# Tail of the per-layer-embedding stage: the last output tile reordered on TensorE, finished in column halves on VectorE, stored in three DMAs

A Trainium2 kernel in raw Bass, reviewed for correctness before it was run.

## The reference

~~~python
import math
import jax, jax.numpy as jnp
from jax import lax
import numpy as np
D_MODEL = 2048
BATCH = 1
SEQ = 256
DEPTH = 1
N_MIXERS = 3
EPS = 1e-6
PLE_DIM = 256
D_FF = -(-8 * D_MODEL // (3 * 256)) * 256
SB_HEAD_DIM = 128
SB_HEADS = D_MODEL // SB_HEAD_DIM
Q_BLOCK = 128
S5_GROUP = 16
S5_GROUPS = D_MODEL // S5_GROUP
S5_STATE = 64
S5_CHUNK = 128
ML_HEADS = 8
ML_QK_DIM = D_MODEL // ML_HEADS // 2
ML_V_DIM = D_MODEL // ML_HEADS
ML_NQK = ML_HEADS * ML_QK_DIM
ML_IN = 2 * ML_NQK + 2 * D_MODEL + 2 * ML_HEADS
ML_CHUNK = 128
N_SB = (DEPTH + 2) // N_MIXERS
N_S5 = (DEPTH + 1) // N_MIXERS
N_ML = DEPTH // N_MIXERS
kernel_name = "hybrid_sb_s5_mlstm_trunk"
def rms_norm(x, g):
    xf = x.astype(jnp.float32)
    y = xf * lax.rsqrt(jnp.mean(xf * xf, axis=-1, keepdims=True) + EPS)
    return (y * g.astype(jnp.float32)).astype(x.dtype)
def split_heads(t, n, d):
    b, l, _ = t.shape
    return t.reshape(b, l, n, d).transpose(0, 2, 1, 3)
def stick_breaking_attention(h, w_in, q_gain, k_gain, w_out):
    bsz, seq, _ = h.shape
    q, k, v = jnp.split(h @ w_in, 3, axis=-1)
    q = rms_norm(split_heads(q, SB_HEADS, SB_HEAD_DIM), q_gain).astype(jnp.float32)
    k = rms_norm(split_heads(k, SB_HEADS, SB_HEAD_DIM), k_gain).astype(jnp.float32)
    v = split_heads(v, SB_HEADS, SB_HEAD_DIM).astype(jnp.float32)
    q = q * (SB_HEAD_DIM ** -0.5)
    nb = seq // Q_BLOCK
    q_blocks = q.reshape(bsz, SB_HEADS, nb, Q_BLOCK, SB_HEAD_DIM).transpose(2, 0, 1, 3, 4)
    key_pos = jnp.arange(seq)
    def block(args):
        qb, b = args
        z = jnp.einsum('bhqd,bhkd->bhqk', qb, k)
        q_pos = b * Q_BLOCK + jnp.arange(Q_BLOCK)
        strict = key_pos[None, :] < q_pos[:, None]
        log_1m = jnp.where(strict, jax.nn.log_sigmoid(-z), 0.0)
        rest = lax.cumsum(log_1m, axis=3, reverse=True) - log_1m
        a = jnp.where(strict, jnp.exp(jax.nn.log_sigmoid(z) + rest), 0.0)
        return jnp.einsum('bhqk,bhkd->bhqd', a, v)
    o = lax.map(block, (q_blocks, jnp.arange(nb)))
    o = o.transpose(1, 0, 3, 2, 4).reshape(bsz, seq, D_MODEL).astype(h.dtype)
    return o @ w_out
def s5_layer(h, w_in, lam_re, lam_im, log_dt, b_re, b_im, c_re, c_im, d_skip, w_glu, w_out):
    bsz, seq, _ = h.shape
    f32 = jnp.float32
    u = (h @ w_in).astype(f32).reshape(bsz, seq, S5_GROUPS, S5_GROUP)
    dt = jnp.exp(log_dt.astype(f32))[:, None]
    lr, li = lam_re.astype(f32), lam_im.astype(f32)
    mag = jnp.exp(lr * dt)
    ar, ai = mag * jnp.cos(li * dt), mag * jnp.sin(li * dt)
    den = lr * lr + li * li
    cr = ((ar - 1.0) * lr + ai * li) / den
    ci = (ai * lr - (ar - 1.0) * li) / den
    br, bi = b_re.astype(f32), b_im.astype(f32)
    bbr = cr[..., None] * br - ci[..., None] * bi
    bbi = cr[..., None] * bi + ci[..., None] * br
    cre, cim, dsk = c_re.astype(f32), c_im.astype(f32), d_skip.astype(f32)
    nc = seq // S5_CHUNK
    u_c = u.reshape(bsz, nc, S5_CHUNK, S5_GROUPS, S5_GROUP).transpose(1, 2, 0, 3, 4)
    a_r = jnp.broadcast_to(ar, (S5_CHUNK, bsz, S5_GROUPS, S5_STATE))
    a_i = jnp.broadcast_to(ai, (S5_CHUNK, bsz, S5_GROUPS, S5_STATE))
    def combine(e1, e2):
        a1r, a1i, x1r, x1i = e1
        a2r, a2i, x2r, x2i = e2
        return (a2r * a1r - a2i * a1i, a2r * a1i + a2i * a1r,
                a2r * x1r - a2i * x1i + x2r, a2r * x1i + a2i * x1r + x2i)
    def chunk_step(carry, uc):
        sr, si = carry
        bur = jnp.einsum('gpc,tbgc->tbgp', bbr, uc)
        bui = jnp.einsum('gpc,tbgc->tbgp', bbi, uc)
        pr, pi, xr, xi = lax.associative_scan(combine, (a_r, a_i, bur, bui), axis=0)
        xr = xr + pr * sr - pi * si
        xi = xi + pr * si + pi * sr
        y = (jnp.einsum('gcp,tbgp->tbgc', cre, xr) - jnp.einsum('gcp,tbgp->tbgc', cim, xi)
             + dsk * uc)
        return (xr[-1], xi[-1]), y
    init = (jnp.zeros((bsz, S5_GROUPS, S5_STATE), f32), jnp.zeros((bsz, S5_GROUPS, S5_STATE), f32))
    _, y = lax.scan(chunk_step, init, u_c)
    y = y.transpose(2, 0, 1, 3, 4).reshape(bsz, seq, D_MODEL).astype(h.dtype)
    g = jax.nn.gelu(y)
    g = g * jax.nn.sigmoid(g @ w_glu)
    return g @ w_out
def mlstm_layer(h, w_in, gate_bias, head_gain, w_out):
    bsz, seq, _ = h.shape
    f32 = jnp.float32
    proj = h @ w_in
    q, k, v, o, gi = jnp.split(proj, [ML_NQK, 2 * ML_NQK, 2 * ML_NQK + D_MODEL, 2 * ML_NQK + 2 * D_MODEL], axis=-1)
    q = split_heads(q, ML_HEADS, ML_QK_DIM).astype(f32)
    k = split_heads(k, ML_HEADS, ML_QK_DIM).astype(f32) * (ML_QK_DIM ** -0.5)
    v = split_heads(v, ML_HEADS, ML_V_DIM).astype(f32)
    gates = gi.astype(f32) + gate_bias.astype(f32)
    i_pre = gates[..., :ML_HEADS].transpose(0, 2, 1)
    log_f = jax.nn.log_sigmoid(gates[..., ML_HEADS:]).transpose(0, 2, 1)
    nc = seq // ML_CHUNK
    def to_chunks(t):
        t = t.reshape(bsz, ML_HEADS, nc, ML_CHUNK, *t.shape[3:])
        return jnp.moveaxis(t, 2, 0)
    causal = jnp.tril(jnp.ones((ML_CHUNK, ML_CHUNK), dtype=bool))
    def step(carry, xs):
        c_st, n_st, m_st = carry
        qc, kc, vc, ic, fc = xs
        bcum = jnp.cumsum(fc, axis=-1)
        dmat = jnp.where(causal, bcum[..., :, None] - bcum[..., None, :] + ic[..., None, :], -jnp.inf)
        inter = bcum + m_st[..., None]
        m_row = jnp.maximum(jnp.max(dmat, axis=-1), inter)
        w = jnp.exp(dmat - m_row[..., None])
        w_inter = jnp.exp(inter - m_row)
        s = jnp.einsum('bhtd,bhsd->bhts', qc, kc) * w
        num = (jnp.einsum('bhts,bhsv->bhtv', s, vc)
               + w_inter[..., None] * jnp.einsum('bhtd,bhdv->bhtv', qc, c_st))
        den = jnp.sum(s, axis=-1) + w_inter * jnp.einsum('bhtd,bhd->bht', qc, n_st)
        h_t = num / jnp.maximum(jnp.abs(den), jnp.exp(-m_row))[..., None]
        b_last = bcum[..., -1]
        dec = b_last[..., None] - bcum + ic
        m_new = jnp.maximum(b_last + m_st, jnp.max(dec, axis=-1))
        wk = jnp.exp(dec - m_new[..., None])
        carry_scale = jnp.exp(b_last + m_st - m_new)
        c_new = carry_scale[..., None, None] * c_st + jnp.einsum('bhsd,bhsv->bhdv', kc * wk[..., None], vc)
        n_new = carry_scale[..., None] * n_st + jnp.einsum('bhs,bhsd->bhd', wk, kc)
        return (c_new, n_new, m_new), h_t
    init = (jnp.zeros((bsz, ML_HEADS, ML_QK_DIM, ML_V_DIM), f32),
            jnp.zeros((bsz, ML_HEADS, ML_QK_DIM), f32),
            jnp.zeros((bsz, ML_HEADS), f32))
    _, hs = lax.scan(step, init, (to_chunks(q), to_chunks(k), to_chunks(v), to_chunks(i_pre), to_chunks(log_f)))
    hs = jnp.moveaxis(hs, 0, 2).reshape(bsz, ML_HEADS, seq, ML_V_DIM).transpose(0, 2, 1, 3)
    hs = rms_norm(hs, head_gain).reshape(bsz, seq, D_MODEL).astype(h.dtype)
    hs = jax.nn.sigmoid(o) * hs
    return hs @ w_out
def swiglu(h, w_gate, w_up, w_down):
    return (jax.nn.silu(h @ w_gate) * (h @ w_up)) @ w_down
def setup_inputs(seed: int = 0) -> dict:
    key = jax.random.key(seed)
    ks = iter(jax.random.split(key, 40))
    def nrm(shape, scale):
        return jax.random.normal(next(ks), shape, jnp.float32) * scale
    D = D_MODEL
    G, P, GS = S5_GROUPS, S5_STATE, S5_GROUP
    n_idx = jnp.arange(P, dtype=jnp.float32)
    f_bias = jnp.linspace(3.0, 6.0, ML_HEADS, dtype=jnp.float32)
    return {
        "x": nrm((BATCH, SEQ, D), 1.0),
        "p": nrm((DEPTH, BATCH, SEQ, PLE_DIM), 1.0),
        "norm_mix": 1.0 + nrm((DEPTH, D), 0.02),
        "norm_ffn": 1.0 + nrm((DEPTH, D), 0.02),
        "sb_w_in": nrm((N_SB, D, 3 * D), D ** -0.5),
        "sb_q_gain": 1.0 + nrm((N_SB, SB_HEAD_DIM), 0.02),
        "sb_k_gain": 1.0 + nrm((N_SB, SB_HEAD_DIM), 0.02),
        "sb_w_out": nrm((N_SB, D, D), D ** -0.5),
        "s5_w_in": nrm((N_S5, D, D), D ** -0.5),
        "s5_lam_re": -0.5 * jnp.exp(nrm((N_S5, G, P), 0.05)),
        "s5_lam_im": math.pi * n_idx + nrm((N_S5, G, P), 0.05),
        "s5_log_dt": jax.random.uniform(next(ks), (N_S5, G), jnp.float32, math.log(1e-3), math.log(1e-1)),
        "s5_b_re": nrm((N_S5, G, P, GS), (2 * GS) ** -0.5),
        "s5_b_im": nrm((N_S5, G, P, GS), (2 * GS) ** -0.5),
        "s5_c_re": nrm((N_S5, G, GS, P), (2 * P) ** -0.5),
        "s5_c_im": nrm((N_S5, G, GS, P), (2 * P) ** -0.5),
        "s5_d": nrm((N_S5, G, GS), 1.0),
        "s5_w_glu": nrm((N_S5, D, D), D ** -0.5),
        "s5_w_out": nrm((N_S5, D, D), D ** -0.5),
        "ml_w_in": nrm((N_ML, D, ML_IN), D ** -0.5),
        "ml_gate_bias": jnp.concatenate([jnp.zeros((ML_HEADS,), jnp.float32), f_bias])[None, :] + nrm((N_ML, 2 * ML_HEADS), 0.1),
        "ml_head_gain": 1.0 + nrm((N_ML, ML_HEADS, ML_V_DIM), 0.02),
        "ml_w_out": nrm((N_ML, D, D), D ** -0.5),
        "ffn_w_gate": nrm((DEPTH, D, D_FF), D ** -0.5),
        "ffn_w_up": nrm((DEPTH, D, D_FF), D ** -0.5),
        "ffn_w_down": nrm((DEPTH, D_FF, D), D_FF ** -0.5),
        "ple_norm": 1.0 + nrm((DEPTH, D), 0.02),
        "ple_w_gate": nrm((DEPTH, D, D), D ** -0.5),
        "ple_w_proj": nrm((DEPTH, PLE_DIM, D), PLE_DIM ** -0.5),
    }
def reference(x, p, norm_mix, norm_ffn, sb_w_in, sb_q_gain, sb_k_gain, sb_w_out,
              s5_w_in, s5_lam_re, s5_lam_im, s5_log_dt, s5_b_re, s5_b_im, s5_c_re, s5_c_im,
              s5_d, s5_w_glu, s5_w_out, ml_w_in, ml_gate_bias, ml_head_gain, ml_w_out,
              ffn_w_gate, ffn_w_up, ffn_w_down, ple_norm, ple_w_gate, ple_w_proj):
    for i in range(DEPTH):
        kind, j = i % N_MIXERS, i // N_MIXERS
        hn = rms_norm(x, norm_mix[i])
        if kind == 0:
            y = stick_breaking_attention(hn, sb_w_in[j], sb_q_gain[j], sb_k_gain[j], sb_w_out[j])
        elif kind == 1:
            y = s5_layer(hn, s5_w_in[j], s5_lam_re[j], s5_lam_im[j], s5_log_dt[j], s5_b_re[j], s5_b_im[j],
                         s5_c_re[j], s5_c_im[j], s5_d[j], s5_w_glu[j], s5_w_out[j])
        else:
            y = mlstm_layer(hn, ml_w_in[j], ml_gate_bias[j], ml_head_gain[j], ml_w_out[j])
        x = x + y
        x = x + swiglu(rms_norm(x, norm_ffn[i]), ffn_w_gate[i], ffn_w_up[i], ffn_w_down[i])
        gate = jax.nn.sigmoid(rms_norm(x, ple_norm[i]) @ ple_w_gate[i])
        x = x + gate * (p[i] @ ple_w_proj[i])
    return x
_drawn_inputs = setup_inputs
def setup_inputs(seed=0):
    import zlib
    import numpy as np
    out = dict(_drawn_inputs(seed))
    spreads = {}
    factors = {'norm_mix': 4.145, 'norm_ffn': 4.869, 'sb_q_gain': 8.0, 'sb_k_gain': 8.0, 'ple_norm': 8.0}
    for name, (base, spread) in spreads.items():
        noise = np.random.default_rng([zlib.crc32(name.encode()), seed]).standard_normal(out[name].shape)
        drawn = base * np.exp(spread * noise) if base else spread * noise
        out[name] = __import__('jax').numpy.asarray(drawn.astype(out[name].dtype))
    for name, factor in factors.items():
        out[name] = (out[name] * factor).astype(out[name].dtype)
    return out
~~~

## The kernel before

This version passed the check below.

Parts that the change does not touch are left out, as marked.

~~~python
import itertools
from contextlib import ExitStack
import numpy as np
import concourse.bass as bass
from concourse import mybir
F32 = mybir.dt.float32
F32R = mybir.dt.float32r
ACT = mybir.ActivationFunctionType
ALU = mybir.AluOpType
AX_X = mybir.AxisListType.X
P = 128
NT = 512
WARM = 5, 1, 4, 2
SPLIT = 3
SQUARES = {2: (0,), 3: (1,), 4: (2,), 5: (3,), 6: (4, 5), 7: (6, 7)}
RING = 4
EPS = 1e-6
ROW = 512
MASKED = -1e30
def trunk(nc, x_in, p_in, g_mix, g_ffn, w_in, g_q, g_k, w_o, w_gate, w_up, w_down, g_ple, w_pg, w_pp, out):
    _, SEQ, D = x_in.shape
    TB = SEQ // P
    KD = D // P
    FF = w_gate.shape[1]
    KF = FF // P
    KP = w_pp.shape[0] // P
    HD = g_q.shape[1]
    HEADS = D // HD
    HG = NT // HD
    GROUPS = HEADS // HG
    XN = D // NT
    FN = FF // NT
    CB = NT // P
    assert TB == 2 and HD == P and D % NT == 0 and FF % NT == 0 and KP == 2 and KD == 16 and HG == 4
    D_UNITS = [[2 * i, 2 * i + 1] for i in range(KD // 2)]
    F_UNITS = [[2 * i, 2 * i + 1] for i in range(KF // 2)]
    G_UNITS = D_UNITS
    DU, FU, EU = len(D_UNITS), len(F_UNITS), len(G_UNITS) + 1
    AU = 3 * DU
    CU = 2 * DU
    B_HEAD = [(t, D_UNITS[u]) for t in range(2) for u in range(6)] + [(t, D_UNITS[u]) for t in range(2) for u in (6, 7)]
    BH = len(B_HEAD)
    B_END = [B_HEAD.index((t, D_UNITS[7])) for t in range(2)]
    assert all(n % RING == 0 for n in (AU, CU, XN * FU, XN * EU, BH, DU))
    A0 = 0
    B0 = A0 + GROUPS * AU
    B2 = B0 + BH
    C0 = B2 + (XN - 2) * DU
    D0 = C0 + FN * CU
    E0 = D0 + XN * FU
    TA, TBO = 0, 3 * GROUPS
    TC = TBO + XN
    TD = TC + 2 * FN
    TE = TD + XN
    A_P0, A_P1 = 0, 0
    B_P0, B_P1 = 2 * GROUPS, GROUPS
    C_P0, C_P1 = B_P0 + 2, B_P1 + 2
    D_P0 = C_P0 + FN
    E_P0, E_P1 = D_P0 + XN, C_P1 + FN
    X_ROUNDS = KD // 2 + 1
    B_LEFT = [(0, B_P0 + 1), (1, B_P1 + 1), (0, B_P0 + 2), (1, B_P1 + 2)]
    SETS0 = X_ROUNDS + 2 * GROUPS
    SETS0_T0, SETS0_T1 = (X_ROUNDS + 1) // 2 + 2 * GROUPS, X_ROUNDS // 2
    C_SET, E_SET = 0, 1
    LAST = XN - 1
    F_TURN, H_TURN, P_TURN = 0, LAST, LAST + FN
    A_EVERY, B_EVERY = 3, 2
    R_AT, W_AT = 3, 6
    Q_TURN, Q_UNITS, Q_HI, Q_LO = 13, 6, 20, 21
    Q = 32
    QN = P // Q
    QUADRANTS = list(itertools.product(range(QN), range(QN)))
    TURN_AT, TURN_UNITS = 2, 5
    TURN_HI, TURN_LO = TURN_AT + TURN_UNITS + 1, TURN_AT + TURN_UNITS + 2
    B_ADD, B_TURN, B_UNITS, B_HI, B_LO = (0, 5, 11), (1, 7, 13), 4, (5, 11, 17), (6, 12, 18)
    with ExitStack() as ctx:
        def sb(name, shape, dt=F32, where=ctx):
            return where.enter_context(nc.sbuf_tensor(name, shape, dt, align_bytes=32))
        def row(name, shape, dt=F32, where=ctx):
            return where.enter_context(nc.sbuf_tensor(name, shape, dt, align_bytes=ROW))
        def sem(name):
            return ctx.enter_context(nc.semaphore(name))
        x = row("x", [P, TB, D])
        xT = [row("xT_hi", [P, KD, SEQ], F32R), row("xT_lo", [P, KD, SEQ], F32R)]
        pT = [row("pT_hi", [P, KP, SEQ], F32R), row("pT_lo", [P, KP, SEQ], F32R)]
        raw = row("raw", [P, RING, 2, NT])
        w_parts = [row("w_hi", [P, RING, 2, NT], F32R), row("w_lo", [P, RING, 2, NT], F32R)]
        stage = row("stage", [P, TB, NT])
        ident = row("ident", [P, P])
        junk = sb("junk", [P, NT])
        gains = sb("gains", [P, 3 * KD + 2])
        MIX, FFN, PLE, QG, KG = 0, KD, 2 * KD, 3 * KD, 3 * KD + 1
        x_ssq = sb("x_ssq", [P, XN, TB])
        pair_sum = sb("pair_sum", [P, 2, TB])
        mean_sq = sb("mean_sq", [P, TB])
        newton = sb("newton", [P, TB * HG])
# ... lines 97 to 128 left out
        acc = [[ctx.enter_context(nc.psum_tensor(f"acc{i}{tb}", [P, NT], F32)) for tb in range(TB)] for i in range(2)]
        Z = ctx.enter_context(nc.psum_tensor("Z", [P, NT], F32))
        R = ctx.enter_context(nc.psum_tensor("R", [P, NT], F32))
        T = [ctx.enter_context(nc.psum_tensor(f"T{i}", [P, 2, SEQ], F32)) for i in range(2)]
        O = T[1]
# ... lines 134 to 160 left out
        side_ready = sem("side_ready")
        side_hi_ready = sem("side_hi_ready")
        side_lo_ready = sem("side_lo_ready")
        x_ssq_ready = sem("x_ssq_ready")
        rstd_ready = sem("rstd_ready")
        pool_step = sem("pool_step")
        squares_ready = sem("squares_ready")
        head_ssq_ready = sem("head_ssq_ready")
        head_ms_ready = sem("head_ms_ready")
        head_r_ready = sem("head_r_ready")
        z_ready = sem("z_ready")
        z_masked = sem("z_masked")
        act_step = sem("act_step")
        softplus_ready = sem("softplus_ready")
        z_free = sem("z_free")
        log_1m_ready = sem("log_1m_ready")
        neg_hi_ready = sem("neg_hi_ready")
        neg_lo_ready = sem("neg_lo_ready")
        rest_ready = sem("rest_ready")
        exponent_ready = sem("exponent_ready")
        weight_ready = sem("weight_ready")
        weight_hi_ready = sem("weight_hi_ready")
        weight_lo_ready = sem("weight_lo_ready")
        v_hi_ready = sem("v_hi_ready")
        o_ready = sem("o_ready")
        oT_hi_ready = sem("oT_hi_ready")
        oT_ready = sem("oT_ready")
        x_stored = sem("x_stored")
        sig_ready = sem("sig_ready")
        x_final = sem("x_final")
        out_done = sem("out_done")
        def left(eng, pair, tiles):
            for tb in range(TB):
                eng.wait_ge(acc_free[pair][tb], tiles)
        def rounds_of_set(k):
            return SETS0_T0 + k + 1, SETS0_T1 + k + 1
        def slot(u):
            return u % RING
        block = ctx.enter_context(nc.Block())
        @block.sync
        def _(sp):
            def load(U, u, blocks, columns):
                n = len(blocks)
                if not isinstance(U, int) or U >= RING:
                    sp.wait_ge(lo_ready, U - RING + 1)
                src = columns[blocks[0] * P:(blocks[0] + n) * P, :].rearrange("(k p) n -> p k n", p=P)
                sp.dma_start(raw[:, slot(u), 0:n, :], src).then_inc(landed[slot(u)], 16)
            def group(g, skip=0):
                for part in range(skip, 3):
                    columns = w_in[:, part * D:(part + 1) * D][:, bass.ts(g, NT)]
                    for u in range(DU):
                        load(A0 + g * AU + part * DU + u, part * DU + u, D_UNITS[u], columns)
            def load_x(r):
                columns = slice(2 * r * P, (2 * r + 2) * P)
                sp.dma_start(x[:, :, columns], x_in[0, :, columns].rearrange("(t p) n -> p t n", p=P)).then_inc(x_loaded[r], 16)
            def load_half(u, i, signal):
                block = D_UNITS[u][i]
                sp.dma_start(raw[:, slot(u), i, :], w_in[block * P:(block + 1) * P, 0:NT]).then_inc(signal, 16)
            def load_x_tile(t):
                for tb in range(TB):
                    sp.dma_start(x[:, tb, bass.ts(t, NT)], x_in[0, tb * P:(tb + 1) * P, bass.ts(t, NT)]).then_inc(x_loaded[2 * t + tb], 16)
            load_x(0)
            for u in range(DU):
# ... lines 224 to 237 left out
            for i, g in enumerate((g_q, g_k)):
                sp.dma_start(gain_rows[2 * KD + i:2 * KD + i + 1, :], g).then_inc(gains_loaded, 16)
            sp.dma_start(p_sb[:, :, :], p_in[0, 0].rearrange("(t p) n -> p t n", p=P)).then_inc(p_loaded, 16)
            group(0, skip=1)
            with nc.Fori(1, GROUPS, engines=[mybir.EngineType.SP], hint_back_edge=True) as g:
                group(g)
            for u, (t, blocks) in enumerate(B_HEAD):
                load(B0 + u, u, blocks, w_o[:, t * NT:(t + 1) * NT])
            with nc.Fori(0, XN - 2, engines=[mybir.EngineType.SP], hint_back_edge=True) as n:
                for u in range(DU):
                    load(B2 + n * DU + u, u, D_UNITS[u], w_o[:, 2 * NT:][:, bass.ts(n, NT)])
            with nc.Fori(0, FN, engines=[mybir.EngineType.SP], hint_back_edge=True) as j:
                for part, w in enumerate((w_gate, w_up)):
                    for u in range(DU):
                        load(C0 + j * CU + part * DU + u, u, D_UNITS[u], w[:, bass.ts(j, NT)])
            for n in range(XN):
                for u in range(FU):
                    load(D0 + n * FU + u, n * FU + u, F_UNITS[u], w_down[:, bass.ts(n, NT)])
            def load_gate(n):
                for u, blocks in enumerate(G_UNITS):
                    load(E0 + n * EU + u, n * EU + u, blocks, w_pg[:, bass.ts(n, NT)])
                load(E0 + n * EU + EU - 1, n * EU + EU - 1, list(range(KP)), w_pp[:, bass.ts(n, NT)])
            def store_out(n):
                for tb in range(TB):
                    sp.wait_ge(x_final, n * TB + tb + 1)
                    sp.dma_start(out[0, tb * P:(tb + 1) * P, :][:, bass.ts(n, NT)],
                                 x[:, tb, bass.ts(n, NT)]).then_inc(out_done, 16)
            load_gate(0)
            for n in range(1, XN):
                load_gate(n)
                store_out(n - 1)
            store_out(XN - 1)
            sp.wait_ge(out_done, 16 * XN * TB)
        @block.gpsimd
        def _(pool):
            HALF_MS = TB * HG
            pool.memset(ident[:, :], 0.0).then_inc(zeroed, 1)
            pool.wait_ge(zeroed, 1)
            pool.affine_select(out=ident[:, :], in_=ident[:, :], compare_op=ALU.not_equal, fill=1.0,
                               base=0, pattern=[[-1, P]], channel_multiplier=1).then_inc(consts_ready, 1)
            pool.memset(masks[:, 0:2, :], 1.0).then_inc(zeroed, 1)
            pool.memset(unseen[:, :, :], 0.0).then_inc(zeroed, 1)
            pool.memset(minus_half[:, :], -0.5).then_inc(zeroed, 1)
            pool.wait_ge(zeroed, 4)
            pool.affine_select(out=masks[:, 0, :], in_=masks[:, 0, :], compare_op=ALU.is_gt, fill=0.0,
                               base=0, pattern=[[-1, P]], channel_multiplier=1).then_inc(consts_ready, 1)
            pool.affine_select(out=unseen[:, :, :], in_=unseen[:, :, :], compare_op=ALU.is_gt, fill=MASKED,
                               base=0, pattern=[[0, 2], [1, P]], channel_multiplier=-1).then_inc(consts_ready, 1)
            def inverse_root(r, ms, n, step, scale=1.0, last=None):
                t = newton[:, 0:n]
                pool.wait_ge(pool_step, step)
                pool.tensor_tensor(r, ms, minus_half[:, 0:n], ALU.pow).then_inc(pool_step, 1)
                pool.wait_ge(pool_step, step + 1)
                pool.tensor_tensor(t, r, r, ALU.mult).then_inc(pool_step, 1)
                pool.wait_ge(pool_step, step + 2)
                pool.tensor_tensor(t, t, ms, ALU.mult).then_inc(pool_step, 1)
                pool.wait_ge(pool_step, step + 3)
                pool.tensor_scalar(t, t, -0.5 * scale, 1.5 * scale, ALU.mult, ALU.add).then_inc(pool_step, 1)
                pool.wait_ge(pool_step, step + 4)
                pool.tensor_tensor(r, r, t, ALU.mult).then_inc(pool_step if last is None else last, 1)
            NORM_STEPS = 8
            HEAD_STEPS = 5
            def norm(which, step):
                pool.wait_ge(x_ssq_ready, XN * TB * (which + 1))
                pool.tensor_tensor(pair_sum[:, :, :], x_ssq[:, 0:2, :], x_ssq[:, 2:4, :], ALU.add).then_inc(pool_step, 1)
                pool.wait_ge(pool_step, step + 1)
                pool.tensor_tensor(mean_sq[:, :], pair_sum[:, 0, :], pair_sum[:, 1, :], ALU.add).then_inc(pool_step, 1)
                pool.wait_ge(pool_step, step + 2)
                pool.tensor_scalar(mean_sq[:, :], mean_sq[:, :], 1.0 / D, EPS, ALU.mult, ALU.add).then_inc(pool_step, 1)
                inverse_root(rstd[:, :], mean_sq[:, :], TB, step + 3)
                pool.wait_ge(pool_step, step + 8)
                pool.tensor_tensor(rstd2[:, :], rstd[:, :], rstd[:, :], ALU.mult).then_inc(rstd_ready, 1)
            def head_norm(n, scale, step, pair_before, tiles_before):
                pool.wait_ge(head_ms_ready, TB * (n + 1))
                pool.tensor_scalar(head_ms[:, :], head_ms[:, :], EPS, 1.0, ALU.add, ALU.mult).then_inc(pool_step, 1)
                left(pool, pair_before, tiles_before)
                inverse_root(head_r[:, :], head_ms[:, :], HALF_MS, step + 1, scale, head_r_ready)
            def store_x(t, pair, tiles):
                left(pool, pair, tiles)
                pool.tensor_copy(x[:, :, bass.ts(t, NT)], stage[:, :, :]).then_inc(x_stored, 1)
            norm(0, 0)
            def head_norms(g):
# ... lines 320 to 331 left out
        def _(act):
# ... lines 333 to 335 left out
            def hi(U, u, n):
                act.wait_ge(landed[slot(u)], 16 * (U // RING + 1) if isinstance(U, int) else U * (16 // RING) + 16 - slot(u) * (16 // RING))
                if not isinstance(U, int) or U >= RING:
                    act.wait_ge(unit_used, U - RING + 1)
                act.activation(w_parts[0][:, slot(u), 0:n, :], raw[:, slot(u), 0:n, :], ACT.Copy).then_inc(hi_ready, 1)
            def turn_x(r):
                act.wait_ge(T_ready, r + 1)
                for k in range(2):
                    c = 2 * r + k
                    last = act.activation(xT[0][:, c, :], T[r % 2][:, k, :], ACT.Copy, scale=gains[:, MIX + c:MIX + c + 1])
                last.then_inc(turned_hi, 1)
            def square_input(i):
                t, tb = i // 2, i % 2
                for half in range(2):
                    act.wait_ge(x_loaded[2 * t + half], 16)
                act.wait_ge(x_ssq_ready, i)
                act.activation(junk[:, :], x[:, tb, t * NT:(t + 1) * NT], ACT.Square,
                               accum_out=x_ssq[:, t, tb:tb + 1]).then_inc(x_ssq_ready, 1)
            def first_units(u):
                if u == 0:
                    act.wait_ge(block_turned, 1)
                    act.activation(xT[0][:, 0, :], T[0][:, 0, :], ACT.Copy, scale=gains[:, MIX:MIX + 1]).then_inc(block_hi_ready, 1)
                else:
                    turn_x(u)
                act.wait_ge(half_landed[u], 16)
                act.activation(w_parts[0][:, slot(u), 0, :], raw[:, slot(u), 0, :], ACT.Copy).then_inc(half_hi_ready, 1)
                if u == 0:
                    act.wait_ge(T_ready, 1)
                    act.activation(xT[0][:, 1, :], R[:, 0:SEQ], ACT.Copy, scale=gains[:, MIX + 1:MIX + 2]).then_inc(turned_hi, 1)
                act.wait_ge(landed[slot(u)], 16)
                act.activation(w_parts[0][:, slot(u), 1, :], raw[:, slot(u), 1, :], ACT.Copy).then_inc(hi_ready, 1)
            def turn_tile(t, gain, k):
                for b in range(2):
                    act.wait_ge(T_ready, SETS0 + 2 * k + b + 1)
                    for i in range(2):
                        c = t * CB + 2 * b + i
                        last = act.activation(xT[0][:, bass.ds(c, 1), :].rearrange("p a s -> p (a s)"), T[b][:, i, :], ACT.Copy,
                                              scale=gains[:, bass.ds(gain + c, 1)])
                    last.then_inc(turned_hi, 1)
            def side_hi(k, t, gain):
                act.wait_ge(side_ready, k + 1)
                for i in range(CB):
                    c = t * CB + i
                    last = act.activation(xT[0][:, bass.ds(c, 1), :].rearrange("p a s -> p (a s)"), side[:, i, :], ACT.Copy,
                                          scale=gains[:, bass.ds(gain + c, 1)])
                last.then_inc(side_hi_ready, 1)
            def square_tile(t, pair, tiles, done):
                left(act, pair, tiles)
                for tb in range(TB):
                    act.wait_ge(x_ssq_ready, done * TB + tb)
                    act.activation(junk[:, :], stage[:, tb, :], ACT.Square,
                                   accum_out=x_ssq[:, bass.ds(t, 1), tb:tb + 1].rearrange("p a b -> p (a b)")).then_inc(x_ssq_ready, 1)
            def square_heads(U, tile, n, pair):
                act.wait_ge(head_ssq_ready, n)
                act.wait_ge(half_done, tile + 1)
                act.activation(squares[:, 0, :], acc[pair][0][:, :], ACT.Square)
                act.wait_ge(unit_used, U + 1)
                act.activation(squares[:, 1, :], acc[pair][1][:, :], ACT.Square).then_inc(squares_ready, 1)
            def turn_heads(to, gain, r, pair_of_heads):
                act.wait_ge(T_ready, X_ROUNDS + r + 1)
                act.activation(to[0][:, 2 * pair_of_heads:2 * pair_of_heads + 2, :], T[0][:, :, :], ACT.Copy,
                               scale=gains[:, gain:gain + 1]).then_inc(turned_hi, 1)
            def keep_v(g, U):
                for tb in range(TB):
                    if tb == 0:
                        act.wait_ge(half_done, 3 * g + 3)
                    else:
                        act.wait_ge(unit_used, U + 1)
                    act.activation(v[0][:, tb, :], acc[0][tb][:, :], ACT.Copy, scale=rstd[:, tb:tb + 1]).then_inc(v_hi_ready, 1)
            def softplus_of(h):
                act.wait_ge(z_masked, h + 1)
# ... lines 407 to 417 left out
            def keep_o(h):
                act.wait_ge(o_ready, h + 1)
                act.activation(oT[0][:, bass.ds(h, 1), :].rearrange("p a s -> p (a s)"), O[:, 0, :], ACT.Copy).then_inc(oT_hi_ready, 1)
            def attend(u, g, every):
                for h in range(HG):
# ... lines 423 to 426 left out
                    if u == every * h + 3:
                        softplus_of(g * HG + h)
            def group(g, first=False):
                U0 = A0 + g * AU
                for u in range(AU):
# ... lines 432 to 442 left out
                    if first and u == DU:
                        act.wait_ge(T_ready, X_ROUNDS)
                        act.activation(pT[0][:, :, :], T[0][:, :, :], ACT.Copy).then_inc(turned_hi, 1)
                    if first and u == DU + 5:
                        act.wait_ge(gains_ready, 2)
# ... lines 448 to 476 left out
            def hidden_hi(j):
                act.wait_ge(side_ready, H_TURN + j + 1)
                act.activation(hT[0][:, bass.ds(j * CB, CB), :], side[:, :, :], ACT.Copy).then_inc(side_hi_ready, 1)
            def gate_up(j, first=False):
                U0 = C0 + j * CU
                for u in range(CU):
# ... lines 483 to 549 left out
        def _(dve):
# ... lines 551 to 627 left out
            def mask_scores(u, g, every):
                for i in range(HG):
                    if u == every * i + 3:
                        h = g * HG + i
                        own = Z[:, 0:3 * P].rearrange("p (b q) -> p b q", q=P)[:, 0:3:2, :]
                        dve.wait_ge(z_ready, h + 1)
                        dve.tensor_tensor(own, own, unseen[:, :, :], ALU.add).then_inc(z_masked, 1)
            def log_terms(h, i):
                neg = neg_parts[i % 2]
                dve.wait_ge(softplus_ready, h + 1)
                dve.wait_ge(neg_lo_ready, h)
                dve.scalar_tensor_tensor(out=neg_log_1m[:, :], in0=Z[:, 0:3 * P], scalar=0.0, in1=softplus[:, :],
                                         op0=ALU.max, op1=ALU.add).then_inc(log_1m_ready, 1)
                dve.scalar_tensor_tensor(out=weight[i][:, :], in0=Z[:, 0:3 * P], scalar=0.0, in1=softplus[:, :],
                                         op0=ALU.min, op1=ALU.subtract).then_inc(z_free, 1)
# ... lines 643 to 661 left out
            def attend(u, g, every):
                for h in range(HG):
# ... lines 664 to 669 left out
                    if u == every * h + 3:
                        log_terms(g * HG + h, h)
            def group(g, first=False):
                U0 = A0 + g * AU
                for u in range(AU):
# ... lines 675 to 724 left out
            def add_residual(t, tile, U, pair, k, sides, stores):
# ... lines 726 to 729 left out
                for tb in range(TB):
                    if tb == 0:
                        dve.wait_ge(half_done, tile + 1)
                    else:
                        dve.wait_ge(unit_used, U + 1)
                    dve.tensor_tensor(stage[:, tb, :], acc[pair][tb][:, :], x[:, tb, bass.ts(t, NT)],
                                      ALU.add).then_inc(acc_free[pair][tb], 1)
            for u, (t, blocks) in enumerate(B_HEAD):
                mask_scores(u, GROUPS - 1, B_EVERY)
# ... lines 739 to 742 left out
            def turn_side(k, i, n, pair, tiles):
# ... lines 744 to 750 left out
                if i == n - 1:
                    last.then_inc(side_ready, 1)
            def side_lo(k, t, gain):
                dve.wait_ge(side_hi_ready, k + 1)
                for i in range(CB):
                    c = t * CB + i
                    last = dve.scalar_tensor_tensor(
# ... lines 758 to 760 left out
                        op0=ALU.mult, op1=ALU.subtract)
                last.then_inc(side_lo_ready, 1)
            def tiles_of_b(step):
                for t in range(LAST):
# ... lines 765 to 773 left out
            def hidden_lo(j):
                dve.wait_ge(side_hi_ready, H_TURN + j + 1)
                dve.tensor_tensor(hT[1][:, bass.ds(j * CB, CB), :], side[:, :, :],
                                  hT[0][:, bass.ds(j * CB, CB), :].bitcast(F32), ALU.subtract).then_inc(side_lo_ready, 1)
            def hidden(j, u):
                if TURN_AT <= u < TURN_AT + TURN_UNITS:
# ... lines 780 to 782 left out
            def times_up(j, U):
                for tb in range(TB):
                    dve.wait_ge(acc_free[0][tb], C_P0 + j + 1)
                    if tb == 0:
                        dve.wait_ge(half_done, TC + 2 * j + 2)
                    else:
                        dve.wait_ge(unit_used, U + 1)
                    dve.tensor_tensor(stage[:, tb, :], stage[:, tb, :], acc[1][tb][:, :], ALU.mult).then_inc(acc_free[1][tb], 1)
            def gate_up(j, first=False):
                U0 = C0 + j * CU
                for u in range(CU):
# ... lines 794 to 805 left out
                    if u == DU + 2:
                        for tb in range(TB):
                            dve.wait_ge(sig_ready, TB * j + tb + 1)
                            dve.scalar_tensor_tensor(out=stage[:, tb, :], in0=acc[0][tb][:, :], scalar=rstd2[:, tb:tb + 1],
                                                     in1=stage[:, tb, :], op0=ALU.mult, op1=ALU.mult).then_inc(acc_free[0][tb], 1)
            gate_up(0, first=True)
            for j in range(1, FN):
                gate_up(j)
            def down(n, first=False):
                for u in range(FU):
                    lo(D0 + n * FU + u, n * FU + u, 2)
# ... lines 817 to 826 left out
                        if u == TURN_LO:
                            side_lo(P_TURN + n - 1, n - 1, PLE)
            down(0, first=True)
            for n in range(1, XN):
                down(n)
            def add_embedding(n, U):
                for tb in range(TB):
                    dve.wait_ge(acc_free[0][tb], E_P0 + n + 1)
                    if tb == 0:
                        dve.wait_ge(half_done, TE + 2 * n + 2)
                    else:
                        dve.wait_ge(unit_used, U + 1)
                    dve.tensor_tensor(stage[:, tb, :], stage[:, tb, :], acc[1][tb][:, :], ALU.mult).then_inc(acc_free[1][tb], 1)
                    dve.wait_ge(acc_free[1][tb], E_P1 + n + 1)
                    part = x[:, tb, bass.ts(n, NT)]
                    dve.tensor_tensor(part, part, stage[:, tb, :], ALU.add).then_inc(x_final, 1)
            def embed(n, first=False):
                U0 = E0 + n * EU
                for u in range(EU):
                    lo(U0 + u, n * EU + u, 2)
                    if u == 1:
                        if first:
                            add_residual(XN - 1, TD + XN - 1, E0 - 1, 0, E_SET, P_TURN + LAST, 2 * XN - 1)
                        else:
                            add_embedding(n - 1, U0 - 1)
                    if first and u == 5:
                        turn_tile(XN - 1, PLE, E_SET)
            embed(0, first=True)
            for n in range(1, XN):
                embed(n)
            add_embedding(XN - 1, E0 + XN * EU - 1)
        @block.tensor
        def _(pe):
            TERMS = ((0, 0), (0, 1), (1, 0))
            def products(U, u, parts, blocks, pair, start, stop, before):
                pe.wait_ge(lo_ready, U + 1)
                for tb in range(TB):
                    if start:
                        pe.wait_ge(acc_free[pair][tb], before)
                    for i, c in enumerate(blocks):
                        for n, (a, w) in enumerate(TERMS):
                            last = pe.matmul(acc[pair][tb][:, :], parts[a][:, c, tb * P:(tb + 1) * P],
                                             w_parts[w][:, slot(u), i, :],
                                             start=(start and i == 0 and n == 0),
                                             stop=(stop and i == len(blocks) - 1 and n == 2))
                    if tb == TB - 1:
                        last.then_inc(unit_used, 1)
                    elif stop:
                        last.then_inc(half_done, 1)
            def first_products(u):
                for i, c in enumerate(D_UNITS[u]):
                    if i == 0:
                        pe.wait_ge(half_lo_ready, u + 1)
                        if u == 0:
                            pe.wait_ge(block_ready, 1)
                        else:
                            pe.wait_ge(T_free[u % 2], u // 2 + 1)
                    else:
                        pe.wait_ge(lo_ready, u + 1)
                        if u == 0:
                            pe.wait_ge(T_free[0], 1)
                    for tb in range(TB):
                        for n, (a, w) in enumerate(TERMS):
                            last = pe.matmul(acc[0][tb][:, :], xT[a][:, c, tb * P:(tb + 1) * P], w_parts[w][:, slot(u), i, :],
                                             start=(u == 0 and i == 0 and n == 0), stop=False)
                last.then_inc(unit_used, 1)
            def turn(b, source, pairs, before):
                pe.wait_ge(T_free[b], before)
                for k in range(2):
                    for tb in range(TB):
                        last = pe.transpose(T[b][:, k, tb * P:(tb + 1) * P],
                                            source[:, tb, (pairs + k) * P:(pairs + k + 1) * P], ident[:, :])
                last.then_inc(T_ready, 1)
            def turn_stage(k, *stages):
                for pair, tiles in stages:
# ... lines 902 to 909 left out
            def scores(h, i, g):
# ... lines 911 to 917 left out
                three(Z[:, 2 * P:3 * P], [a[:, P:2 * P] for a in k], [a[:, P:2 * P] for a in q],
                      False, True).then_inc(z_ready, 1)
            def rest(h, i):
                pe.wait_ge(neg_lo_ready, h + 1)
                pe.wait_ge(exponent_ready, h)
                for n, part in enumerate(neg_parts[i % 2]):
                    pe.matmul(R[:, 0:3 * P], later[:, :], part[:, :], start=(n == 0), stop=False)
                    last = pe.matmul(R[:, P:2 * P], ones[:, :], part[:, 2 * P:3 * P], start=False, stop=(n == 1))
                last.then_inc(rest_ready, 1)
            def weigh(h, i, g):
                pe.wait_ge(weight_lo_ready, h + 1)
# ... lines 929 to 933 left out
                three(O[:, 0, P:2 * P], [a[:, 1, head] for a in v], [a[:, 2 * P:3 * P] for a in w],
                      False, True).then_inc(o_ready, 1)
            def attend(u, g, every):
                for h in range(HG):
# ... lines 938 to 944 left out
            def turn_input(r):
                if r < KD // 2:
                    for half in ((r,) if r < KD // 4 else (r - r % 2, r - r % 2 + 1)):
                        pe.wait_ge(x_loaded[half], 16)
                    turn(r % 2, x, 2 * r, r // 2)
                else:
                    pe.wait_ge(p_loaded, 16)
                    turn(0, p_sb, 0, r // 2)
            def group(g, first=False):
                U0 = A0 + g * AU
                for u in range(AU):
# ... lines 956 to 986 left out
            for k, to in enumerate((T[0][:, 0, :], R[:, 0:SEQ])):
                for tb in range(TB):
                    last = pe.transpose(to[:, tb * P:(tb + 1) * P], x[:, tb, k * P:(k + 1) * P], ident[:, :])
                last.then_inc(T_ready if k else block_turned, 1)
            keep_busy(WARM[2])
            turn_input(1)
# ... lines 993 to 997 left out
            for u, (t, blocks) in enumerate(B_HEAD):
                attend(u, GROUPS - 1, B_EVERY)
                if blocks[-1] >= HEADS - HG:
                    pe.wait_ge(oT_ready, blocks[-1] + 1)
                products(B0 + u, u, oT, blocks, t, blocks[0] == 0, blocks[-1] == KD - 1, (B_P0, B_P1)[t])
            for n in range(XN - 2):
                pair, tiles = B_LEFT[n + 2]
                for u in range(DU):
                    products(B2 + n * DU + u, u, oT, D_UNITS[u], pair, u == 0, u == DU - 1, tiles - 1)
            def gate_up(j, first=False):
                for u in range(CU):
                    part, k = divmod(u, DU)
# ... lines 1010 to 1016 left out
                            pe.wait_ge(T_free[k % 2], rounds_of_set(C_SET)[k % 2])
                    products(C0 + j * CU + u, u, xT, D_UNITS[k], part, k == 0, k == DU - 1, (C_P0, C_P1)[part] + j)
            gate_up(0, first=True)
            with nc.Fori(1, FN, engines=[mybir.EngineType.PE], hint_back_edge=True) as j:
                gate_up(j)
            def down(n, first=False):
                for u in range(FU):
                    if first and u == 0:
                        pe.wait_ge(side_lo_ready, H_TURN + FN - 1)
                    if first and F_UNITS[u][0] == KF - CB:
                        pe.wait_ge(side_lo_ready, H_TURN + FN)
                    products(D0 + n * FU + u, n * FU + u, hT, F_UNITS[u], 0, u == 0, u == FU - 1, D_P0 + n)
            down(0, first=True)
            for n in range(1, XN):
                down(n)
            def embed(n, first=False):
                for u in range(EU):
                    U = E0 + n * EU + u
                    if first and u == 2:
                        turn_stage(E_SET, (0, E_P0))
                    if u < EU - 1:
                        if first:
                            t, b = divmod(G_UNITS[u][-1] // 2, 2)
                            if t < LAST:
                                pe.wait_ge(side_lo_ready, P_TURN + t + 1)
                            else:
                                pe.wait_ge(T_free[b], rounds_of_set(E_SET)[b])
                        products(U, n * EU + u, xT, G_UNITS[u], 0, u == 0, u == EU - 2, E_P0 + n)
                    else:
                        products(U, n * EU + u, pT, list(range(KP)), 1, True, True, E_P1 + n)
            embed(0, first=True)
            for n in range(1, XN):
                embed(n)
_INS = ["x", "p", "norm_mix", "norm_ffn", "sb_w_in", "sb_q_gain", "sb_k_gain", "sb_w_out",
        "ffn_w_gate", "ffn_w_up", "ffn_w_down", "ple_norm", "ple_w_gate", "ple_w_proj"]
_FLAT = ("sb_w_in", "sb_w_out", "ffn_w_gate", "ffn_w_up", "ffn_w_down", "ple_w_gate", "ple_w_proj")
def kernel(**inputs):
    import concourse.bacc as bacc
    from concourse.bass_utils import run_bass_kernel_spmd
    nc = bacc.Bacc("TRN2", target_bir_lowering=False, num_devices=1)
    arrays, args = {}, []
    for name in _INS:
        a = np.ascontiguousarray(inputs[name])
        if name in _FLAT:
            a = a.reshape(a.shape[1:])
        arrays[f"in_{name}"] = a
        args.append(nc.dram_tensor(f"in_{name}", a.shape, mybir.dt.from_np(a.dtype), kind="ExternalInput").ap())
    out = nc.dram_tensor("out_0", inputs["x"].shape, F32, kind="ExternalOutput").ap()
    trunk(nc, *args, out)
    r = run_bass_kernel_spmd(nc, [arrays], core_ids=[0])
    return r.results[0]["out_0"]
~~~

## The change

The change shortens the serial tail after the last matmul. In the last column tile, TensorE finishes the gate for rows 0–127, then their embedding product, and only then the same for rows 128–255, so that the sigmoid, multiply, add and store of the first rows overlap the remaining matmuls. The last 128 rows are split into two 256-column halves, the second accumulated in the idle bank `Z`, so that VectorE can drain one half while TensorE fills the other. Each finished piece is stored by its own DMA.

~~~diff
--- before.py
+++ after.py
@@ -62,8 +62,9 @@
     SETS0 = X_ROUNDS + 2 * GROUPS
     SETS0_T0, SETS0_T1 = (X_ROUNDS + 1) // 2 + 2 * GROUPS, X_ROUNDS // 2
     C_SET, E_SET = 0, 1
     LAST = XN - 1
+    HALF = NT // 2
     F_TURN, H_TURN, P_TURN = 0, LAST, LAST + FN
     A_EVERY, B_EVERY = 3, 2
     R_AT, W_AT = 3, 6
     Q_TURN, Q_UNITS, Q_HI, Q_LO = 13, 6, 20, 21
@@ -187,8 +188,9 @@
         oT_ready = sem("oT_ready")
         x_stored = sem("x_stored")
         sig_ready = sem("sig_ready")
         x_final = sem("x_final")
+        last_half_done = sem("last_half_done")
         out_done = sem("out_done")
         def left(eng, pair, tiles):
             for tb in range(TB):
                 eng.wait_ge(acc_free[pair][tb], tiles)
@@ -265,10 +267,18 @@
             load_gate(0)
             for n in range(1, XN):
                 load_gate(n)
                 store_out(n - 1)
-            store_out(XN - 1)
-            sp.wait_ge(out_done, 16 * XN * TB)
+            def store_last():
+                n, tb = XN - 1, TB - 1
+                sp.wait_ge(x_final, n * TB + 1)
+                sp.dma_start(out[0, 0:P, :][:, bass.ts(n, NT)], x[:, 0, bass.ts(n, NT)]).then_inc(out_done, 16)
+                for half in range(2):
+                    columns = slice(n * NT + half * HALF, n * NT + (half + 1) * HALF)
+                    sp.wait_ge(x_final, n * TB + 2 + half)
+                    sp.dma_start(out[0, tb * P:(tb + 1) * P, columns], x[:, tb, columns]).then_inc(out_done, 16)
+            store_last()
+            sp.wait_ge(out_done, 16 * (XN * TB + 1))
         @block.gpsimd
         def _(pool):
             HALF_MS = TB * HG
             pool.memset(ident[:, :], 0.0).then_inc(zeroed, 1)
@@ -853,9 +863,29 @@
                         turn_tile(XN - 1, PLE, E_SET)
             embed(0, first=True)
             for n in range(1, XN):
                 embed(n)
-            add_embedding(XN - 1, E0 + XN * EU - 1)
+            def add_last_embedding(U):
+                n, tb = XN - 1, TB - 1
+                dve.wait_ge(acc_free[0][0], E_P0 + n + 1)
+                dve.wait_ge(half_done, TE + 2 * n + 2)
+                dve.tensor_tensor(stage[:, 0, :], stage[:, 0, :], acc[1][0][:, :], ALU.mult).then_inc(acc_free[1][0], 1)
+                dve.wait_ge(acc_free[1][0], E_P1 + n + 1)
+                part = x[:, 0, bass.ts(n, NT)]
+                dve.tensor_tensor(part, part, stage[:, 0, :], ALU.add).then_inc(x_final, 1)
+                dve.wait_ge(acc_free[0][tb], E_P0 + n + 1)
+                for half in range(2):
+                    if half == 0:
+                        dve.wait_ge(last_half_done, 1)
+                    else:
+                        dve.wait_ge(unit_used, U + 1)
+                    columns = slice(half * HALF, (half + 1) * HALF)
+                    dve.tensor_tensor(stage[:, tb, columns], stage[:, tb, columns], (acc[1][tb], Z)[half][:, 0:HALF],
+                                      ALU.mult).then_inc(acc_free[1][tb], 1)
+                    dve.wait_ge(acc_free[1][tb], E_P1 + n + 1 + half)
+                    part = x[:, tb, n * NT + half * HALF:n * NT + (half + 1) * HALF]
+                    dve.tensor_tensor(part, part, stage[:, tb, columns], ALU.add).then_inc(x_final, 1)
+            add_last_embedding(E0 + XN * EU - 1)
         @block.tensor
         def _(pe):
             TERMS = ((0, 0), (0, 1), (1, 0))
             def products(U, u, parts, blocks, pair, start, stop, before):
@@ -1043,11 +1073,40 @@
                                 pe.wait_ge(T_free[b], rounds_of_set(E_SET)[b])
                         products(U, n * EU + u, xT, G_UNITS[u], 0, u == 0, u == EU - 2, E_P0 + n)
                     else:
                         products(U, n * EU + u, pT, list(range(KP)), 1, True, True, E_P1 + n)
+            def last_tile():
+                n, blocks = XN - 1, G_UNITS[-1]
+                for u in range(EU - 2):
+                    products(E0 + n * EU + u, n * EU + u, xT, G_UNITS[u], 0, u == 0, False, E_P0 + n)
+                gate, embedding = E0 + n * EU + EU - 2, E0 + n * EU + EU - 1
+                def gate_half(tb):
+                    for i, c in enumerate(blocks):
+                        for m, (a, w) in enumerate(TERMS):
+                            last = pe.matmul(acc[0][tb][:, :], xT[a][:, c, tb * P:(tb + 1) * P],
+                                             w_parts[w][:, slot(n * EU + EU - 2), i, :],
+                                             start=False, stop=(i == len(blocks) - 1 and m == 2))
+                    return last
+                def embedding_part(to, tb, columns):
+                    for c in range(KP):
+                        for m, (a, w) in enumerate(TERMS):
+                            last = pe.matmul(to, pT[a][:, c, tb * P:(tb + 1) * P],
+                                             w_parts[w][:, slot(n * EU + EU - 1), c, columns],
+                                             start=(c == 0 and m == 0), stop=(c == KP - 1 and m == 2))
+                    return last
+                pe.wait_ge(lo_ready, gate + 1)
+                gate_half(0).then_inc(half_done, 1)
+                pe.wait_ge(lo_ready, embedding + 1)
+                pe.wait_ge(acc_free[1][0], E_P1 + n)
+                embedding_part(acc[1][0][:, :], 0, slice(0, NT)).then_inc(half_done, 1)
+                gate_half(1).then_inc(unit_used, 1)
+                pe.wait_ge(acc_free[1][1], E_P1 + n)
+                embedding_part(acc[1][1][:, 0:HALF], 1, slice(0, HALF)).then_inc(last_half_done, 1)
+                embedding_part(Z[:, 0:HALF], 1, slice(HALF, NT)).then_inc(unit_used, 1)
             embed(0, first=True)
-            for n in range(1, XN):
+            for n in range(1, XN - 1):
                 embed(n)
+            last_tile()
 _INS = ["x", "p", "norm_mix", "norm_ffn", "sb_w_in", "sb_q_gain", "sb_k_gain", "sb_w_out",
         "ffn_w_gate", "ffn_w_up", "ffn_w_down", "ple_norm", "ple_w_gate", "ple_w_proj"]
 _FLAT = ("sb_w_in", "sb_w_out", "ffn_w_gate", "ffn_w_up", "ffn_w_down", "ple_w_gate", "ple_w_proj")
 def kernel(**inputs):
~~~

## The check

The check is the build for the chip, then a run in the instruction-level simulator with its race detector on. The run must end, and the outputs must be finite and agree with the reference within bounds. The ways it can end:

A. it passes
B. a data race: two accesses to the same memory (SBUF, PSUM or DRAM) that nothing orders, a PSUM bank conflict among them
C. a semaphore race: a wait that different increments can meet, or an increment or clear that is not ordered with a wait and can change what the wait sees
D. deadlock or hang: instructions wait on each other for ever, whether the build finds the cycle, the simulator stops, or the run times out
E. NaN or inf turns up in an output or on the way
F. wrong values: finite, but they differ from the reference by more than the check allows
G. a read of memory that was never written or still holds another tile's data, or an access out of bounds
H. the build refuses the kernel: no space, an operand or instruction that the hardware rules do not allow, or a check of the builder such as low-precision accumulation
I. the chip stops the program with an error

## The review, before the run

The sizes are XN = 4, TB = 2, DU = 8, EU = 9, RING = 4, KP = 2 and HALF = 256. The last tile has n = 3.

**Matmul coverage.** `range(EU - 2)` runs gate units 0–6 with `stop=False`, and `gate_half` adds `G_UNITS[-1]`, which is unit 7. Row halves 0 and 1 each get all 16 blocks and three terms. Only u = 0 sets `start`. The slots are `slot(34)` = 2 and `slot(35)` = 3, the same as `products` would use. The order of sums per element is unchanged.

**half_done.** The seven `products` calls add nothing because `stop` is False. `gate_half(0)` brings it to TE+2n+1 and the first embedding to TE+2n+2, as VectorE expects.

**unit_used.** Units 0–6 add one each, `gate_half(1)` adds the gate's, and the `Z` product adds the embedding's. The final value is E0+36, and VectorE waits `U + 1` = E0+36. The gate's increment now comes after the embedding for rows 0–127, but it still follows the last read of its slot.

**Deadlock.** TensorE waits `lo_ready, embedding + 1` before `gate_half(1)`. That split needs the ScalarE copy, which waits `unit_used, U - RING + 1`, i.e. unit 31, long since issued. VectorE issues every `lo` of the tile before `add_last_embedding`. A cycle would need ScalarE to take the last tile's sigmoid before its last `hi`. That code is not shown, but VectorE handles the previous tile at `u == 1`, which suggests the sigmoid sits after the copies.

**acc[0] (gate).** ScalarE presumably reads rows 0–127 after `half_done` and rows 128–255 after the gate's `unit_used`, as `keep_v` does. This is the place that deserves the least trust. If the hidden sigmoid took rows 128–255 on `half_done` TE+2n+2, the new order would let it read an unfinished bank. The file's convention argues against that.

**acc[1].** The waits `acc_free[1][0]` and `acc_free[1][1]` ≥ E_P1+n match the old `before`. VectorE reads `acc[1][1]` after `last_half_done`, while TensorE writes `Z`, which is another bank. The eight banks are four acc, Z, R and two T, each [128, 512] fp32, so no bank is shared. This agrees with the Trainium skill's "PSUM — Partial Sum Buffer", which has the collision rule per bank and quadrant.

**Z.** Its earlier readers include ScalarE's softplus and VectorE's `mask_scores` and `log_terms`. VectorE waits `softplus_ready`, and TensorE has since waited on many later VectorE increments, so those reads are ordered. `start=True` on the first product overwrites the old contents, and VectorE reads only `[:, 0:HALF]`, all of it written.

**VectorE in-place chain.** For rows 0–127, the multiply raises `acc_free[1][0]` to E_P1+n+1, which the add waits for. For rows 128–255, the multiplies raise `acc_free[1][1]` to E_P1+n+1 and E_P1+n+2, and the waits are `E_P1 + n + 1 + half`. No read-after-write goes without a semaphore. Both halves follow the `acc_free[0][tb]` wait, so the sigmoid in `stage` is complete.

**x_final and stores.** Six increments precede this tile. The three adds give 7, 8 and 9, and SP waits n*TB+1 = 7, then 8, then 9. The halves of `x` are disjoint 1024-byte runs, so a store never reads what VectorE still writes. `out_done` gets six DMAs plus three, and the wait is 16·9.

**Skipped preconditions.** `first` is False for n = 3, so the `side_lo_ready` and `T_free` waits are not needed again. `embed` now covers n = 1, 2 on TensorE only, while VectorE keeps its `embed(3)` for the splits, as needed.

**Operands.** The moving operand of each column half is [128, 256] F32R, the outputs are one bank or less, and each VectorE op has at most one PSUM input. No new SBUF is used, and there is one more semaphore.

**Numerics.** The arithmetic is the same, only split by columns.

Chances: A 91%, B 3%, C 1%, D 2%, E 0.5%, F 1%, G 0.5%, H 1%, I 0%.

Forecast: A

## The result

The version passed the check. It also gave the right result on a Trainium2 chip.

## An earlier try

An earlier version of this change failed with a data race:

~~~text
PsumBankConflict: PSUM bank conflict (core 0): DVE READ(acc11) and the earlier PE WRITE(acc11) both use PSUM bank 3, partitions 0-31, and nothing orders them: the earlier instruction is PE instruction #5496 and engine DVE is only synchronized with PE instructions through #5490. Two engines may not access one 2048-byte PSUM bank within the same 32-partition quadrant at the same time, reads included and whether or not their bytes overlap (here partitions 0-127 on PE and 0-127 on DVE): the bank is one single-ported RAM per partition and the hardware does not arbitrate. On trn2 the NEFF runs to completion and NRT reports TRAINIUM_NC_ERROR_TYPE_PSUM_COLLISION (NRT_EXEC_COMPLETED_WITH_ERR, code 1004), a colliding read can return corrupted data and a colliding Activation or DVE write is mostly dropped; measured for every pairing of a PE write, an Activation read or write and a DVE read or write in one block, clean across quadrants and across banks. Order the two with a semaphore wait, or put them on different banks. (neuron-cc's scheduler fences such pairs, in a pass concourse does not run; Tile serializes the accesses to each PSUM bank.)
[cut]
~~~

From that version to this one:

~~~diff
--- before.py
+++ after.py
@@ -873,19 +873,19 @@
                 part = x[:, 0, bass.ts(n, NT)]
                 dve.tensor_tensor(part, part, stage[:, 0, :], ALU.add).then_inc(x_final, 1)
                 dve.wait_ge(acc_free[0][tb], E_P0 + n + 1)
                 for half in range(2):
                     if half == 0:
                         dve.wait_ge(last_half_done, 1)
                     else:
                         dve.wait_ge(unit_used, U + 1)
                     columns = slice(half * HALF, (half + 1) * HALF)
-                    dve.tensor_tensor(stage[:, tb, columns], stage[:, tb, columns], acc[1][tb][:, columns],
+                    dve.tensor_tensor(stage[:, tb, columns], stage[:, tb, columns], (acc[1][tb], Z)[half][:, 0:HALF],
                                       ALU.mult).then_inc(acc_free[1][tb], 1)
                     dve.wait_ge(acc_free[1][tb], E_P1 + n + 1 + half)
                     part = x[:, tb, n * NT + half * HALF:n * NT + (half + 1) * HALF]
                     dve.tensor_tensor(part, part, stage[:, tb, columns], ALU.add).then_inc(x_final, 1)
             add_last_embedding(E0 + XN * EU - 1)
         @block.tensor
         def _(pe):
             TERMS = ((0, 0), (0, 1), (1, 0))
             def products(U, u, parts, blocks, pair, start, stop, before):
@@ -1080,35 +1080,34 @@
                     products(E0 + n * EU + u, n * EU + u, xT, G_UNITS[u], 0, u == 0, False, E_P0 + n)
                 gate, embedding = E0 + n * EU + EU - 2, E0 + n * EU + EU - 1
                 def gate_half(tb):
                     for i, c in enumerate(blocks):
                         for m, (a, w) in enumerate(TERMS):
                             last = pe.matmul(acc[0][tb][:, :], xT[a][:, c, tb * P:(tb + 1) * P],
                                              w_parts[w][:, slot(n * EU + EU - 2), i, :],
                                              start=False, stop=(i == len(blocks) - 1 and m == 2))
                     return last
-                def embedding_part(tb, columns, start):
+                def embedding_part(to, tb, columns):
                     for c in range(KP):
                         for m, (a, w) in enumerate(TERMS):
-                            last = pe.matmul(acc[1][tb][:, columns], pT[a][:, c, tb * P:(tb + 1) * P],
+                            last = pe.matmul(to, pT[a][:, c, tb * P:(tb + 1) * P],
                                              w_parts[w][:, slot(n * EU + EU - 1), c, columns],
-                                             start=(start and c == 0 and m == 0), stop=(c == KP - 1 and m == 2),
-                                             skip_group_check=True)
+                                             start=(c == 0 and m == 0), stop=(c == KP - 1 and m == 2))
                     return last
                 pe.wait_ge(lo_ready, gate + 1)
                 gate_half(0).then_inc(half_done, 1)
                 pe.wait_ge(lo_ready, embedding + 1)
                 pe.wait_ge(acc_free[1][0], E_P1 + n)
-                embedding_part(0, slice(0, NT), True).then_inc(half_done, 1)
+                embedding_part(acc[1][0][:, :], 0, slice(0, NT)).then_inc(half_done, 1)
                 gate_half(1).then_inc(unit_used, 1)
                 pe.wait_ge(acc_free[1][1], E_P1 + n)
-                embedding_part(1, slice(0, HALF), True).then_inc(last_half_done, 1)
-                embedding_part(1, slice(HALF, NT), False).then_inc(unit_used, 1)
+                embedding_part(acc[1][1][:, 0:HALF], 1, slice(0, HALF)).then_inc(last_half_done, 1)
+                embedding_part(Z[:, 0:HALF], 1, slice(HALF, NT)).then_inc(unit_used, 1)
             embed(0, first=True)
             for n in range(1, XN - 1):
                 embed(n)
             last_tile()
 _INS = ["x", "p", "norm_mix", "norm_ffn", "sb_w_in", "sb_q_gain", "sb_k_gain", "sb_w_out",
         "ffn_w_gate", "ffn_w_up", "ffn_w_down", "ple_norm", "ple_w_gate", "ple_w_proj"]
 _FLAT = ("sb_w_in", "sb_w_out", "ffn_w_gate", "ffn_w_up", "ffn_w_down", "ple_w_gate", "ple_w_proj")
 def kernel(**inputs):
     import concourse.bacc as bacc
~~~

## Which parts matter

Each of these was run through the same check:

- the change without its part at lines 269 to 270 (from `store_out(XN - 1)`) of the kernel before: failed with a data race ("RaceCondition: Single-core race (core 0) / WRITE(x) without proper synchronization with prior op READ(x) that updates out_done to 128, but this WRITE only waited on out_done >= 64. The prior op is SDMA packets on HWDGE queue of SP (qSPDynamicHW) engines 0,1,2,3,4,5,6,7,8,9,10,11,12,13,14,15 (#451 on engine 0). / Prior Instruction I-789 :  SP DMACopy wait:S[x_final]>=8 out=[dt.float32@out_0_set+263680:[[2048, 128], [1, 512]]] in=[dt.float32@x_set+3584:[[4096, 128], [1, 512]]] queue=qSPDynamicHW mode=Copy oob_is_err=True cce_op=AluOpType.bypass single_pack")
- the change without its part at lines 857 to 857 (from `add_embedding(XN - 1, E0 + XN * EU - 1)`) of the kernel before: deadlocked ("DeadlockException: Deadlock detected! / simulate(): machine quiescent with 5 timeline(s) still parked — deadlock: /   core 0 I-791: parked on SemWait { wait: SyncWait { sync_type: semaphore, id: 172, ant_name: Some("x_final"), wait_mode: sem_ge_imm, wait_value: Some(9), wait_reg: None }, receive_overhead_ns: 0 }")
- the change without its part at lines 1047 to 1050 (from `embed(0, first=True)`) of the kernel before: deadlocked ("DeadlockException: Deadlock detected! / simulate(): machine quiescent with 9 timeline(s) still parked — deadlock: /   core 0 I-4831: parked on SemWait { wait: SyncWait { sync_type: semaphore, id: 173, ant_name: Some("last_half_done"), wait_mode: sem_ge_imm, wait_value: Some(1), wait_reg: None }, receive_overhead_ns: 7 }")

## Why

**VectorE reading while TensorE fills the other half.** This is the riskiest place, and the earlier try decides it. That version put both column halves of rows 128–255 into `acc[1][tb]`. VectorE started on the first half after `last_half_done` while TensorE was still writing the second half.

The tool named the pair: a VectorE read and a TensorE write, both on acc11, bank 3, with nothing ordering them. Each half is KP × 3 = 6 matmuls. The reported numbers, a write at #5496 against synchronization through #5490, differ by six, which fits the second half running past the signal. The columns were disjoint, but the message says that does not matter. The Trainium skill's "PSUM — Partial Sum Buffer" states the same rule per bank and 32-partition quadrant.

This version sends the second half to another bank: `embedding_part(Z[:, 0:HALF], 1, slice(HALF, NT))`. VectorE follows with `(acc[1][tb], Z)[half][:, 0:HALF]`. During the overlap VectorE reads `acc[1][1]` and TensorE writes `Z`. VectorE then reads `Z` only after `dve.wait_ge(unit_used, U + 1)`. Here U + 1 = E0+36, the count that the `Z` product itself brings.

**Fresh sums in `Z`.** `start=(c == 0 and m == 0)` makes the first matmul overwrite what attention left there. VectorE reads only the 256 columns written.

**The stores.** The three adds of the last tile bring `x_final` to 7, 8 and 9. SP waits `n * TB + 1` = 7 for rows 0–127 and `n * TB + 2 + half` = 8 and 9 for the halves.

With the old `store_out(XN - 1)` kept, the check failed with a data race. The DMA at x_set+3584 (tb = 1, tile 3) read 512 columns after `S[x_final]>=8`. By the counts, 8 means only the first 256 of them are final. The add that would raise `x_final` to 9 still writes the rest.

**VectorE and SP.** With the old `add_embedding(XN - 1, ...)` kept, VectorE finishes after two adds and `x_final` stops at 8. SP, later in the chain, parks on 9, as the tool printed. No other instruction shown would raise it.

**TensorE and VectorE.** With the old loop over `embed(n)` kept, TensorE's last call raises only `half_done` and `unit_used`. VectorE passes rows 0–127 and then parks on `last_half_done` ≥ 1, which nothing increments. The three parts of the change therefore stand or fall together.

**Rows 128–255 of the gate.** `gate_half(1).then_inc(unit_used, 1)` now comes after the embedding for rows 0–127. Had the ScalarE sigmoid taken those rows on the second `half_done`, it would have met TensorE in one bank. Its wait is in a part left out. In the passing run the race detector reported nothing against the actual wait.

**The in-place chain.** The add waits `E_P1 + n + 1 + half`, which equals the count after the multiply of the same half. Dropping `+ half` would leave the second add unordered after its multiply (not run).

**Not settled.** No run isolates the order of attention's last uses of `Z` against its new use, and none tests `Z` without `start`. Nothing shown measures whether the tail became shorter.

## On a chip

The result states that this version also gave the right output on a Trainium2 chip, so the pass is not the only evidence. A simulator pass alone would leave open how the real overlap of the VectorE and TensorE streams falls out; by the Trainium skill's "PSUM — Partial Sum Buffer", a collision there is not arbitrated, ends in status 1004 and can corrupt the data. No chip timing is shown.

## The review in hindsight

The forecast of A was right. The deciding step was "VectorE reads `acc[1][1]` after `last_half_done`, while TensorE writes `Z`, which is another bank", backed by counting the eight banks. The earlier try failed exactly here: it had the second half in `acc[1][1]` as well, and its semaphore counts were the same as in this version.

The `x_final` counts 7, 8 and 9 against SP's waits were the second step that mattered. The race with the old store kept confirms that 8 no longer means the whole last tile is ready.

The place the review trusted least, the sigmoid's wait on rows 128–255 of the gate, was argued from the file's convention because the line is left out. The passing run reported no race there.

## What to carry to other kernels

When one output tile is split so that one engine drains part of it while TensorE fills the rest, put the parts in different PSUM banks (or quadrants). Disjoint columns and a correct semaphore per part do not help if the next part is still being written to the same bank and quadrant. Check as well that each part's read waits for that part's writes, and that the borrowed bank's earlier readers are ordered before its first new write. When a split adds completion increments, recount every waiter: a store that waits the old count can read data not yet final, and a producer left with the old count can leave its consumer parked for ever.
